# A change to a kernel

A Trainium2 kernel in Tile. Each change is traced through the code before it is run; then its result is given, and at the end why.

## The inputs

From the reference program:

~~~python
D_MODEL = 1024
BATCH = 1
SEQ = 1024
DEPTH = 2
HEAD_DIM = 64
SB_HEADS = 8
SB_WIDTH = SB_HEADS * HEAD_DIM
NSA_HEADS = 8
NSA_KV_HEADS = 2
NSA_GROUP = NSA_HEADS // NSA_KV_HEADS
NSA_WIDTH = NSA_HEADS * HEAD_DIM
NSA_KV_WIDTH = NSA_KV_HEADS * HEAD_DIM
CMP_LEN = 32
CMP_STRIDE = 16
CMP_HIDDEN = 128
SLC_BLOCK = 64
SLC_TOPK = 8
WINDOW = 256
Q_BLOCK = 128
ROPE_THETA = 10000.0
EPS = 1e-6
NEG = -1e30
FORCE = 1e4
IN_SIZES = (SB_WIDTH, SB_WIDTH, SB_WIDTH, SB_WIDTH,
            NSA_WIDTH, NSA_KV_WIDTH, NSA_KV_WIDTH, NSA_KV_WIDTH, NSA_KV_WIDTH, NSA_KV_WIDTH, NSA_KV_WIDTH,
            NSA_WIDTH, 3 * NSA_HEADS, D_MODEL, D_MODEL)
N_IN = sum(IN_SIZES)
kernel_name = "hybrid_stickbreaking_nsa_adaln"
_drawn_inputs = setup_inputs
def setup_inputs(seed: int = 0) -> dict:
    key = jax.random.key(seed)
    ks = jax.random.split(key, 24)
    L, D, d = DEPTH, D_MODEL, HEAD_DIM
    nrm = lambda k, shape, s: jax.random.normal(k, shape, jnp.float32) * s
    return {
        "x": nrm(ks[0], (BATCH, SEQ, D), 1.0),
        "c": nrm(ks[1], (BATCH, D), 1.0),
        "ada_w": nrm(ks[2], (L, D, 3 * D), 0.5 * D ** -0.5),
        "ada_b": nrm(ks[3], (L, 3 * D), 0.01),
        "norm_g": 1.0 + nrm(ks[4], (L, D), 0.02),
        "w_in": nrm(ks[5], (L, D, N_IN), D ** -0.5),
        "q_norm_g": 1.0 + nrm(ks[6], (L, d), 0.02),
        "kc_norm_g": 1.0 + nrm(ks[7], (L, d), 0.02),
        "ks_norm_g": 1.0 + nrm(ks[8], (L, d), 0.02),
        "kw_norm_g": 1.0 + nrm(ks[9], (L, d), 0.02),
        "cmp_pe_k": nrm(ks[10], (L, CMP_LEN, d), 0.1),
        "cmp_w1_k": nrm(ks[11], (L, CMP_LEN * d, CMP_HIDDEN), (CMP_LEN * d) ** -0.5),
        "cmp_w2_k": nrm(ks[12], (L, CMP_HIDDEN, d), CMP_HIDDEN ** -0.5),
        "cmp_pe_v": nrm(ks[13], (L, CMP_LEN, d), 0.1),
        "cmp_w1_v": nrm(ks[14], (L, CMP_LEN * d, CMP_HIDDEN), (CMP_LEN * d) ** -0.5),
        "cmp_w2_v": nrm(ks[15], (L, CMP_HIDDEN, d), CMP_HIDDEN ** -0.5),
        "w_proj_a": nrm(ks[16], (L, SB_WIDTH, D), SB_WIDTH ** -0.5),
        "w_proj_b": nrm(ks[17], (L, NSA_WIDTH, D), NSA_WIDTH ** -0.5),
        "w_out": nrm(ks[18], (L, D, D), D ** -0.5),
    }
def setup_inputs(seed=0):
    import zlib
    import numpy as np
    out = dict(_drawn_inputs(seed))
    spreads = {}
    factors = {'ada_b': 8.0,
     'norm_g': 8.0,
     'q_norm_g': 8.0,
     'kc_norm_g': 8.0,
     'ks_norm_g': 8.0,
     'kw_norm_g': 8.0,
     'cmp_pe_k': 8.0,
     'cmp_w1_k': 5.159,
     'cmp_w2_k': 4.986,
     'cmp_pe_v': 8.0}
    for name, (base, spread) in spreads.items():
        noise = np.random.default_rng([zlib.crc32(name.encode()), seed]).standard_normal(out[name].shape)
        drawn = base * np.exp(spread * noise) if base else spread * noise
        out[name] = __import__('jax').numpy.asarray(drawn.astype(out[name].dtype))
    for name, factor in factors.items():
        out[name] = (out[name] * factor).astype(out[name].dtype)
    return out
~~~

## The kernel

This version passes the check below. Parts that the changes do not touch are left out, as marked.

~~~python
import numpy as np
import concourse.bass as bass
from concourse import mybir
F32 = mybir.dt.float32
F32R = mybir.dt.float32r
BF16 = mybir.dt.bfloat16
I32 = mybir.dt.int32
AF = mybir.ActivationFunctionType
ALU = mybir.AluOpType
AX = mybir.AxisListType
PSUM = bass.MemoryType.PSUM
DRAM = bass.MemoryType.DRAM
P = 128
S = 1024
D = 1024
KD = D // P
NT = S // P
HD = 64
NEG = -1e30
# ... lines 20 to 25 left out
def make_consts():
    parts = []
    def put(name, a):
# ... lines 29 to 31 left out
        parts.append(a)
    p = np.arange(P)
    put("ident", np.eye(P))
# ... lines 35 to 39 left out
    put("b_mask", np.concatenate([np.where(k > q, 0.0, NEG), zero, zero, zero, causal], axis=1))
# ... lines 41 to 46 left out
    add = np.where(j > cur, NEG, 0.0)
    add = np.where((j == 0) | (j == cur - 1), 1e4, add)
    add = np.where(j == cur, 2e4, add)
    put("imp_keep", np.where((j > cur) | (j == 0) | (j == cur - 1) | (j == cur), 0.0, 1.0))
    put("imp_add", add)
# ... lines 52 to 56 left out
    pos = np.arange(S).reshape(NT, P).T
# ... lines 58 to 62 left out
    put("sin_c", s)
    return np.ascontiguousarray(np.concatenate(parts, axis=1))
CONSTS = make_consts()
NMASK = CONST_COLS["cos"][0]
class Trunk:
    def __init__(self, tc, I, O, depth=2, dbg=None):
        self.tc, self.nc, self.I, self.O, self.depth = tc, tc.nc, I, O, depth
        self.dbg = dbg or {}
        self.n = 0
        self.fill = []
# ... lines 73 to 79 stand in the diff
        self.tail = 0.15
        self.rpd = 7.0
        self.nh0 = 6.0
        self.nhd = 2.5
        self.lag = 3
        self.wbufs = 4
        self.rawb = 3
        self.wb = 6
        self.trb = 3
        self.scb = 2
        self.adb = 5
    def tl(self, pool, shape, dt, tag, **k):
        self.n += 1
        return pool.tile(list(shape), dt, tag=tag, name=f"{tag}_{self.n}", **k)
    def cst(self, name):
        a, b = CONST_COLS[name]
        return self.consts[:, a - 2 * P:b - 2 * P]
    def load_consts(self):
        nc = self.nc
        nc.sync.dma_start(self.consts, self.I["consts"][:, 2 * P:NMASK])
        strict = self.tl(self.stage, [P, 512], F32, "sz")[:, :P]
        nc.sync.dma_start(strict, self.I["consts"][:, P:2 * P])
        nc.vector.tensor_copy(self.identb, self.ident)
        nc.vector.tensor_copy(self.mask["m_strict"], strict)
        nc.vector.tensor_copy(self.mask["m_causal"], self.cst("b_mask")[:, 512:640])
    def split(self, src, hi, lo):
        nc = self.nc
        nc.scalar.copy(hi, src)
        nc.vector.tensor_tensor(lo, src, hi.bitcast(F32), ALU.subtract)
    def rsqrt(self, pool, ss, n, inv, tag, on_pool=False):
# ... lines 110 to 114 left out
        nc.vector.tensor_scalar(v, ss, inv, EPS, ALU.mult, ALU.add)
        nc.vector.tensor_scalar(yi, v.bitcast(I32), 1, None, ALU.logical_shift_right)
        nc.vector.tensor_scalar(yi, yi, -1, 0x5F3759DF, ALU.mult, ALU.add)
        y = yi.bitcast(F32)
        for _ in range(3):
            if on_pool:
                nc.gpsimd.tensor_tensor(t, y, y, ALU.mult)
                nc.gpsimd.tensor_tensor(t, t, v, ALU.mult)
                nc.gpsimd.tensor_scalar(t, t, -0.5, 1.5, ALU.mult, ALU.add)
                nc.gpsimd.tensor_tensor(y, y, t, ALU.mult)
            else:
                nc.vector.tensor_tensor(t, y, y, ALU.mult)
                nc.vector.scalar_tensor_tensor(t, t, -0.5, v, ALU.mult, ALU.mult)
                nc.vector.scalar_tensor_tensor(y, t, 1.5, y, ALU.add, ALU.mult)
# ... lines 129 to 142 left out
    def split_raw(self, raw):
        n = raw.shape[2]
        w = self.tl(self.wpool, [P, 2, 2, 280], F32R, "w", bufs=self.wb)
# ... lines 146 to 149 left out
    def mm3_gen(self, ps, pairs, cost):
        nc = self.nc
        n = len(pairs)
        for x, ((lh, ll), (rh, rl)) in enumerate(pairs):
# ... lines 154 to 163 left out
    def n_pairs(self, w, t, act, ncols):
        hi, lo = act[t // 4]
        sl = slice(t % 4 * P, t % 4 * P + P)
# ... lines 167 to 169 left out
        ps = self.tl(self.pproj, [P, 512], F32, "proj", bufs=2)
# ... lines 171 to 173 left out
        ps = self.tl(self.pproj, [P, 512], F32, "proj", bufs=2)[:, :ncols]
        self.run_gen(self.mm3_gen(ps, self.n_pairs(w, t, act, ncols), 0.000417 * ncols))
        return ps
    def n_units(self, w, ts, act, ncols):
        ps = [self.tl(self.pproj, [P, 512], F32, "proj", bufs=2)[:, :ncols] for _ in ts]
        gens = [self.mm3_gen(p, self.n_pairs(w, t, act, ncols), 0.000417 * ncols) for p, t in zip(ps, ts)]
        for g in gens:
            for _ in range(3 * KD - 3):
# ... lines 182 to 185 left out
    def tick(self, us):
        self.clock += us
        while self.later and self.later[0][0] <= self.clock:
            self.later.pop(0)[2]()
    def defer(self, us, f):
        self.seq += 1
        self.later.append((self.clock + us, self.seq, f))
# ... lines 193 to 208 left out
    def pump(self, us):
        self.debt += us
# ... lines 211 to 219 left out
    def drain_fill(self, kind=None):
        while any(kind in (None, k) for k, _ in self.fill):
            self.run_gen(self.fill.pop(0)[1])
        self.debt = 0.0
    def run_jobs(self, jobs):
        for n in range(len(jobs) + 1):
            B = jobs[n - 1][1] if n else []
            A = jobs[n][0] if n < len(jobs) else []
            us = jobs[n - 1][2] if n else self.start_us
            merged = []
            for x in range(max(len(A), len(B))):
                merged += A[x:x + 1] + B[x:x + 1]
            for f in merged:
                f()
                self.pump(us * (1 - self.tail) / len(merged))
            self.pump(us * self.tail)
    def run(self):
        tc, nc, I = self.tc, self.nc, self.I
        with tc.tile_pool(name="const", bufs=1) as cp, \
# ... lines 239 to 248 left out
            self.ident = self.tl(cp, [P, P], F32, "ident")
# ... lines 250 to 260 left out
            for l in range(self.depth):
                dst = self.O["out"] if l == self.depth - 1 else self.tl(self.dram, [S, D], F32, f"x{l + 1}")
                act = self.layer(l, act, xsrc, dst)
                xsrc = dst
    def vectors(self, pool, l):
# ... lines 266 to 272 left out
        pt = self.tl(self.ptr, [P, 512], F32, "tr", bufs=self.trb)
        nc.tensor.transpose(pt[:, 0:n], rows, self.ident[0:n, 0:n])
        cols = self.tl(pool, [P, 32], F32, "vcols")
        nc.vector.tensor_copy(cols[:, 0:n], pt[:, 0:n])
# ... lines 277 to 280 left out
    def mod_part(self, pool, l, part, sc, tag, steps):
        nc = self.nc
        acc = self.tl(pool, [P, D], F32, tag, bufs=1)
        def step(k):
# ... lines 285 to 288 left out
            else:
                nc.vector.scalar_tensor_tensor(acc, a, sc[:, k:k + 1], acc, ALU.mult, ALU.add)
        for k in range(KD):
            steps.append(lambda k=k: step(k))
        return acc
    def mod_cols(self, acc, pool=None, tag="proj", bufs=2, k0=0, k1=KD):
        ps = self.tl(pool or self.pproj, [P, 512], F32, tag, bufs=bufs)
        for k in range(k0, k1):
            self.nc.tensor.matmul(ps[:, k:k + 1], acc[:, k * P:(k + 1) * P], self.ones[:, 0:1], start=True, stop=True)
        return ps[:, 0:KD]
    def mod_ab(self, l, pool, steps):
        nc, I = self.nc, self.I
        sc = self.sc
        B = self.tl(self.lay, [P, KD], F32, "Bcol", bufs=2)
        A = self.tl(self.lay, [P, KD], F32, "Acol", bufs=2)
        ab, gn = self.vectors(pool, l)
        self.mods[l] = (A, B)
        def fin(part, ps):
            if part == 1:
                nc.vector.scalar_tensor_tensor(A, ps, 1.0, ab[:, 1], ALU.add, ALU.add)
                nc.vector.tensor_tensor(A, A, gn, ALU.mult)
            else:
                nc.vector.tensor_tensor(B, ps, ab[:, 0], ALU.add)
# ... lines 312 to 316 left out
    def mod_gate(self, l, pool, steps):
# ... lines 318 to 322 left out
        def rows():
            for h in range(2):
                ps = self.tl(self.pproj, [P, 512], F32, "proj", bufs=2)
                nc.tensor.matmul(ps, self.ones, acc[:, h * 512:(h + 1) * 512], start=True, stop=True)
                nc.vector.tensor_tensor(gate[:, h * 512:(h + 1) * 512], ps, gate[:, h * 512:(h + 1) * 512], ALU.add)
# ... lines 328 to 342 left out
        ps = self.tl(self.ptr, [P, 512], F32, "tr", bufs=self.trb)
# ... lines 344 to 346 left out
    def modulate(self, pool, src, a, b, hi, lo, bufs=2, on_scalar=False):
# ... lines 348 to 356 left out
    def norm_first(self):
        tc, nc, I = self.tc, self.nc, self.I
        rope = self.open_rope(0)
        with tc.tile_pool(name="norm0", bufs=1, reuse_waits="tile") as pool:
            A = self.tl(self.lay, [P, KD], F32, "Acol", bufs=2)
            B = self.tl(self.lay, [P, KD], F32, "Bcol", bufs=2)
# ... lines 363 to 376 left out
            def add(part, k0, k1):
# ... lines 378 to 469 left out
    def norm_half(self, l, pool, x4, half):
        nc = self.nc
        A, B = self.mods[l]
# ... lines 473 to 516 left out
    def rope_raw(self, pool, ps, rt, t, kinds, ss, tag, bufs):
# ... lines 518 to 526 left out
        for kd in range(kinds):
            h = slice(kd * per, (kd + 1) * per)
            A = rt[:, 0, t, kd:kd + 1].to_broadcast([P, per, HD])
            nc.vector.tensor_tensor(t2[:, h], x[:, h], A, ALU.mult)
            for o in range(2):
                B = rt[:, 1, t, kd:kd + 1, o * 32:o * 32 + 32].to_broadcast([P, per, 32])
# ... lines 533 to 537 left out
    def compress_in(self, ps, half, xs):
        st = self.pair()
# ... lines 540 to 562 left out
    def compress(self, pool, l, kv, xs, then):
# ... lines 564 to 567 left out
        nc.sync.dma_start(w2, I["cmp_w2_" + kv][l])
        pt = self.tl(self.ptr, [P, 512], F32, "tr", bufs=self.trb)
        nc.tensor.transpose(pt[:, 0:16], pe, self.ident[0:16, 0:16])
        pv = pt[:, 0:16].rearrange("p (n j) -> p j n", j=8)
        self.split(pv, xs[:, 0, :, 2, 0:2], xs[:, 1, :, 2, 0:2])
        def hidden():
            ws = self.take()
            ps = self.tl(self.pav, [P, 512], F32, "av", bufs=1)[:, 0:192]
            pairs = []
            for j in range(16):
                a, b = j // 4, j % 4
                c = (b % 2) * P
                pairs.append(((ws[a][:, 0, b // 2, c:c + P], ws[a][:, 1, b // 2, c:c + P]),
# ... lines 581 to 586 left out
            nc.vector.tensor_scalar(u, ps[:, 0:128], bias, None, ALU.add)
            nc.scalar.activation(sg, u, AF.Sigmoid)
            nc.vector.tensor_tensor(u, u, sg, ALU.mult)
            def out():
                po = self.tl(self.pav, [P, 512], F32, "av", bufs=1)[:, 0:64]
# ... lines 592 to 595 left out
    def early(self, l, act):
# ... lines 597 to 600 left out
        with tc.tile_pool(name=f"mod{l}", bufs=1, side="right", reuse_waits="tile") as mods:
            pool = early.__enter__()
            rtk, rtq, rtc = self.rope
            nc.gpsimd.memset(self.VCS.bitcast(F32), 0.0)
            w = None if self.first else self.take()
            xs = []
            for u in range(2):
# ... lines 608 to 610 left out
                xs.append(x)
# ... lines 612 to 615 left out
            def qk_unit(w, kinds, rt, row0):
                for th in range(2):
                    ss = self.tl(pool, [P, 16], F32, "rpss", bufs=2)
                    raw = []
                    for x in range(4):
                        t = th * 4 + x
                        ps = self.n_unit(w, t, act, 256)
                        raw.append(self.rope_raw(pool, ps, rt, t, kinds, ss[:, x * 4:x * 4 + 4], "rp", 6))
                    r = self.rsqrt(pool, ss, 16, 1.0 / HD, "rp")
                    for x in range(4):
                        nc.vector.tensor_tensor(raw[x], raw[x],
                                                r[:, x * 4:x * 4 + 4].unsqueeze(2).to_broadcast([P, 4, HD]), ALU.mult)
                    def store(raw=raw, th=th):
                        for tp in range(2):
                            pt = self.tl(self.ptr, [P, 512], F32, "tr", bufs=self.trb)
                            for pr in range(2):
                                for x in range(2):
                                    nc.tensor.transpose(
                                        pt[:, pr * 256 + x * P:pr * 256 + x * P + P],
                                        raw[tp * 2 + x][:, pr * 2:pr * 2 + 2].rearrange("p a b -> p (a b)"), self.ident)
                            st = self.pair()
                            self.split(pt, st[:, 0], st[:, 1])
                            c = (th * 2 + tp) * 256
                            for a in range(2):
                                r = row0 + a * P
                                nc.sync.dma_start(QK[:, r:r + P, c:c + 256].rearrange("l p t -> p l t"),
                                                  st[:, :, a * 256:a * 256 + 256].bitcast(F32))
# ... lines 643 to 645 left out
            def got_k(pk):
# ... lines 647 to 652 left out
                def store():
                    pt = self.tl(self.ptr, [P, 512], F32, "tr", bufs=self.trb)
                    nc.tensor.transpose(pt[:, 0:P], R.rearrange("p a b -> p (a b)"), self.ident)
                    self.split(pt[:, 0:P], self.KCS[:, 0], self.KCS[:, 1])
                self.defer(6.0, store)
            def got_v(pv):
                vv = self.tl(pool, [P, 2, HD], F32R, "vv")
                self.split(pv, vv[:, 0], vv[:, 1])
                for g in range(2):
                    for par in range(2):
                        nc.sync.dma_start(self.VCS[par * 64:par * 64 + 64, g, par, :].bitcast(F32),
# ... lines 664 to 666 left out
            for t in range(NT):
                ps = self.n_unit(w, t, act, 280)
                self.store_v(ps, t, 8)
                nc.scalar.activation(self.G[:, t, :], ps[:, 256:280], AF.Sigmoid)
# ... lines 671 to 675 left out
            for z in range(4):
# ... lines 677 to 682 left out
                for u in range(2):
                    for half in range(2):
                        ps = self.t_unit(w, u, half, act)
                        s = self.tl(self.stage, [P, 512], F32, "sz")
# ... lines 687 to 696 left out
                        self.z_store = nc.sync.dma_start(self.SZ[r0:r0 + P, half * 512:half * 512 + 512], s)
                if z == 0:
# ... lines 699 to 703 left out
                    self.kv, self.qs, self.qkv = {}, {}, {}
                    loads = self.nsa_first()
            for _ in loads:
# ... lines 707 to 710 left out
    def store_v(self, ps, t, h0):
# ... lines 712 to 715 left out
        nc.sync.dma_start(self.VD[t * P:(t + 1) * P, h0:h0 + 4, :], vt.bitcast(F32))
    def load_stack_k(self, pool, row, tag="kk"):
        nc = self.nc
        k = self.tl(pool, [P, 2, S], F32R, tag)
# ... lines 720 to 727 left out
    def scores(self, q, k, c0, c1, masks):
        nc = self.nc
        n = c1 - c0
        ps = self.tl(self.psc, [P, 512], F32, "sc", bufs=self.scb)[:, :n]
        nc.tensor.matmul(ps, q, k[:, 0, c0:c1], start=True, stop=False)
        nc.tensor.matmul(ps, q, k[:, 1, c0:c1], start=False, stop=not masks)
        for x, (c, m) in enumerate(masks):
# ... lines 735 to 737 left out
    def transposed(self, pool, blocks):
        nc = self.nc
        pt = self.tl(self.ptr, [P, 512], F32, "tr", bufs=self.trb)
        for x, b in enumerate(blocks):
            if b is not None:
                nc.tensor.transpose(pt[:, x * P:x * P + P], b, self.ident)
        hi = self.tl(pool, [P, 512], F32R, "wh", bufs=self.wbufs)
        lo = self.tl(pool, [P, 512], F32R, "wl", bufs=self.wbufs)
        live = [x for x, b in enumerate(blocks) if b is not None]
        runs = []
        for x in live:
            if runs and runs[-1][1] == x:
                runs[-1][1] = x + 1
            else:
                runs.append([x, x + 1])
        for a, b in runs:
            self.split(pt[:, a * P:b * P], hi[:, a * P:b * P], lo[:, a * P:b * P])
        return hi, lo
    def av(self, ps, items, first, last):
        nc = self.nc
        n = len(items)
        for x, (lhsT, hi, lo, (a, b), (c, d)) in enumerate(items):
            nc.tensor.matmul(ps[:, c:d], lhsT, hi[:, a:b], start=(first and x == 0), stop=False, skip_group_check=True)
            nc.tensor.matmul(ps[:, c:d], lhsT, lo[:, a:b], start=False, stop=(last and x == n - 1),
                             skip_group_check=True)
    def finish_pair(self, pool, o, row, m, gate_row):
        nc = self.nc
        sz = self.tl(pool, [P, 256], F32, "szl", bufs=1)
        nc.sync.dma_start(sz, self.SZ[gate_row:gate_row + P, m * 256:m * 256 + 256])
        nc.vector.tensor_tensor(o, o, sz, ALU.mult)
        nc.sync.dma_start(self.AD[row:row + P, m * 256:m * 256 + 256], o)
    def merge(self, pool, ps, o, par):
        nc = self.nc
        a = par * 64
        b = 64 - a
        t = self.tl(pool, [P, 256], F32, "mt", bufs=1)
        nc.scalar.copy(t[a:a + 64], ps[b:b + 64, 0:256])
        nc.vector.tensor_tensor(o[a:a + 64], ps[a:a + 64, 0:256], t[a:a + 64], ALU.add)
    def nsa_load_kv(self, g):
        if g < 2:
            pool = self.kvq_pool
            self.kv[g] = (self.load_stack_k(pool, 1536 + g * 64), self.load_stack_k(pool, 1664 + g * 64),
                          self.load_v(pool, 8 + g), self.load_v(pool, 10 + g))
    def nsa_first(self):
# ... lines 782 to 790 left out
        self.kv[0] = (ks, kw, vs, self.load_v(pool, 10))
        yield
    def nsa_load_q(self, n):
# ... lines 794 to 802 left out
        self.qs[n] = q
# ... lines 804 to 806 left out
    def sb_load(self, head):
# ... lines 808 to 811 left out
        q = self.tl(self.kvq_pool, [P, S], F32R, "q")
        for hl in range(2):
            self.nc.scalar.dma_start(q[hl * 64:hl * 64 + 64].bitcast(F32), self.QK[hl, head * 64:head * 64 + 64, :])
        self.qkv[head] = (q, k, v)
    def nsa(self, l):
        tc, nc = self.tc, self.nc
        with tc.tile_pool(name=f"nsa{l}", bufs=2, reuse_waits="tile") as pool:
            kv, qs, cmp = self.kv, self.qs, {}
            load_kv, load_q = self.nsa_load_kv, self.nsa_load_q
            def cmp_job(n):
                g, m = n // 4, n % 4
                st = {"sel": [None, None], "pg": [None, None]}
# ... lines 824 to 857 stand in the diff
        i = 2 * m + x
        nn = 8 * (i + 1)
        ps = self.tl(self.psc, [P, 512], F32, "sc", bufs=self.scb)[:, 0:8 * nn].rearrange("p (h l n) -> p h l n", h=4, l=2)
        for h in range(4):
            nc.tensor.matmul(ps[:, h], q[:, h, x * P:x * P + P], self.KCS[:, :, g * 64:g * 64 + nn],
                             start=True, stop=True)
        mk = self.cst("m_cmp")[:, 64 - 8 * i:64 - 8 * i + nn]
        s = self.tl(pool, [P, 4, nn], F32, "cs", bufs=1)
        mx = self.tl(pool, [P, 4], F32, "cmx")
        rs = self.tl(pool, [P, 4], F32, "crs")
        nc.vector.tensor_tensor(s, ps[:, :, 0], mk.unsqueeze(1).to_broadcast([P, 4, nn]), ALU.add)
        nc.vector.tensor_tensor(s, ps[:, :, 1], s, ALU.add)
        nc.vector.tensor_reduce(mx, s, AX.X, ALU.max)
        nc.vector.tensor_tensor(s, s, mx.unsqueeze(2).to_broadcast([P, 4, nn]), ALU.subtract)
        nc.scalar.activation(s, s, AF.Exp)
        nc.vector.tensor_reduce(rs, s, AX.X, ALU.add)
# ... lines 874 to 898 stand in the diff
    def nsa_select(self, pool, i, p, nn):
        nc = self.nc
        im = self.tl(pool, [P, 72], F32, "im", bufs=1)
        nc.gpsimd.memset(im, 0.0)
        nc.vector.tensor_reduce(im[:, 1:1 + nn], p.rearrange("p h n -> p n h"), AX.X, ALU.add)
        b = self.tl(pool, [P, 16], F32, "ib")
        nc.vector.tensor_reduce(b, im[:, 1:65].rearrange("p (j r) -> p j r", r=4), AX.X, ALU.add)
        nc.vector.tensor_tensor(b, b, im[:, 0:64:4], ALU.add)
        a = (i - 4) * 16
        nc.vector.tensor_tensor(b, b, self.cst("imp_keep")[:, a:a + 16], ALU.mult)
        nc.vector.tensor_tensor(b, b, self.cst("imp_add")[:, a:a + 16], ALU.add)
        top = self.tl(pool, [P, 8], F32, "itop")
        nc.vector.max(top, b)
        rep = self.tl(pool, [P, 16], F32, "irep")
        nc.vector.match_replace(rep, top, b, -2e30)
# ... lines 914 to 994 stand in the diff
            if a < m:
                stages.append((
                    lambda a=a: [es()[x][:, kt * P:kt * P + P] for kt in (2 * a, 2 * a + 1) for x in range(2)],
                    lambda a=a: [(v()[:, 2 * a, :], (0, 256), (0, 256)), (v()[:, 2 * a + 1, :], (256, 512), (0, 256))]))
            else:
                k = 2 * a * P
                stages.append((
                    lambda k=k: [es()[0][:, k:k + P], es()[1][:, k:k + P], es()[1][:, k + P:k + 2 * P]],
                    lambda a=a: [(v()[:, 2 * a, :], (0, 256), (0, 256)),
                                 (v()[:, 2 * a + 1, :], (256, 384), (128, 256))]))
        return stages
    def pipeline(self, pool, stages, ps, first):
        tr = {}
        n = len(stages)
        def t(a):
            tr[a] = self.transposed(pool, stages[a][0]())
        def c(a):
            hi, lo = tr.pop(a)
            self.av(ps(), [(v, hi, lo, r, o) for v, r, o in stages[a][1]()], first and a == 0, a == n - 1)
        out = []
        g = self.lag
        for a in range(n + g):
            if a < n:
                out.append(lambda a=a: t(a))
            if a >= g:
                out.append(lambda a=a: c(a - g))
        return out
    def sb(self, l):
        tc, nc = self.tc, self.nc
        with tc.tile_pool(name=f"sb{l}", bufs=2, reuse_waits="tile") as pool:
            qkv = self.qkv
            def job(head, m, st):
                hs = {}
                A, B = [], []
                for x in range(2):
                    A += self.sb_scores(pool, m, x, lambda: qkv[head], hs)
                def begin():
                    if m == 0:
                        self.sb_load(head + 1)
                    hs["ps"] = self.tl(self.pav, [P, 512], F32, "av", bufs=1)
                bursts = self.pipeline(pool, self.av_stages(pool, m, lambda: (hs["e", 0], hs["e", 1]),
                                                            lambda: qkv[head][2]), lambda: hs["ps"], True)
                B.append(lambda: (begin(), bursts[0]()))
                B += bursts[1:]
                def fin():
                    if head % 2 == 0:
                        st[m] = self.tl(pool, [P, 256], F32, f"o{m}", bufs=1)
                    self.merge(pool, hs["ps"], st[m], head % 2)
                    if head % 2 == 1:
                        self.finish_pair(pool, st[m], head // 2 * 128, m, 512 + head // 2 * 128)
                B.append(fin)
                return A, B, self.sb_us[m]
            jobs = []
            st = {}
            for head in range(8):
                for m in range(4):
                    jobs.append(job(head, m, st))
            self.run_jobs(jobs)
    def sb_scores(self, pool, m, x, qkv, hs):
        nc = self.nc
        i = 2 * m + x
        nk = (i + 1) * P
        def chunk(c0):
            q, k, _ = qkv()
            if c0 == 0:
                hs["e", x] = self.tl(pool, [P, S], F32, "E", bufs=4)
                hs["c", x] = self.tl(pool, [P, S + 8], F32, "C", bufs=3)
                nc.gpsimd.memset(hs["c", x][:, nk:nk + 1], 1.0)
            e, c = hs["e", x], hs["c", x]
            c1 = min(nk, c0 + 512)
            ps = self.scores(q[:, i * P:i * P + P], k, c0, c1, [(i * P, "m_strict")] if c1 == nk else [])
            nc.scalar.activation(c[:, c0:c1], ps, AF.Sigmoid, scale=-(HD ** -0.5))
            nc.scalar.activation(e[:, c0:c1], ps, AF.Sigmoid, scale=HD ** -0.5)
            if c1 == nk:
                rev = c[:, nk - 1::-1]
                nc.vector.tensor_tensor_scan(rev, rev, rev, 1.0, ALU.mult, ALU.bypass)
                nc.vector.tensor_tensor(e[:, 0:nk], e[:, 0:nk], c[:, 1:nk + 1], ALU.mult)
        return [lambda c0=c0: chunk(c0) for c0 in range(0, nk, 512)]
    def queue_projections(self, l, act):
        nc = self.nc
        def t_group(what, r0):
            w = self.take()
            for u in range(2):
                for half in range(2):
                    ps = self.tl(self.pproj, [P, 512], F32, "proj", bufs=2)
                    yield from self.mm3_gen(ps, self.t_pairs(w, u, half, act), 0.213)
                    r = slice(r0 + u * P, r0 + u * P + P)
                    c = slice(half * 512, half * 512 + 512)
# ... lines 1083 to 1086 left out
                    else:
                        s = self.tl(self.stage, [P, 512], F32, "sz")
                        nc.scalar.copy(s, ps)
                        nc.sync.dma_start(self.MD[r, c], s)
        def v_group(h0):
            w = self.take()
            for t in range(NT):
                ps = self.tl(self.pproj, [P, 512], F32, "proj", bufs=2)[:, 0:256]
                yield from self.mm3_gen(ps, self.n_pairs(w, t, act, 256), 0.107)
                self.store_v(ps, t, h0)
        for a in range(2):
            self.fill += [("sb", t_group("qk", 512 + a * 256)), ("sb", t_group("qk", a * 256)), ("sb", v_group(a * 4))]
        for a in range(8):
            self.fill.append(("gate", t_group("m", a * 256)))
    def plan_layer(self, l):
# ... lines 1102 to 1107 left out
        def kv(c0, gates):
            def f(kc):
                r = [(win[:, kc:kc + 2, c0:c0 + 512].rearrange("p k (s c) -> p k s c", c=256)[:, :, :, 0:128],
                      0, 256, 128)]
                if gates:
                    r.append((win[:, kc:kc + 2, NG:NG + 24], 256, 280, 0))
                return r
            return lambda: self.load_group(f, 280 if gates else 256)
# ... lines 1116 to 1123 left out
        p = [raw(KC) if l == 0 else cols(KC), kv(KS, False), kv(VS, True), lambda: self.w1_group(l, "k"), cols(NQ),
# ... lines 1125 to 1129 left out
        for _ in range(1 if l == self.depth - 1 else 2):
            p += [proj(c * 256) for c in range(4)] + [outp(c * 256) for c in range(4)]
        self.plan += p
    def output(self, l, xsrc, dst):
# ... lines 1134 to 1136 left out
        def load(half):
            hi, lo = ab[half]
            steps = []
            for k0, k1 in ((4, 8), (0, 3), (3, 4)):
                nc.gpsimd.dma_start(lo[:, k0:k1, :].bitcast(F32), self.AD[k0 * P:k1 * P, half * 512:half * 512 + 512]
                                    .rearrange("(k p) t -> p k t", p=P))
                steps += [lambda k=k: self.split(lo[:, k].bitcast(F32), hi[:, k], lo[:, k]) for k in range(k0, k1)]
# ... lines 1144 to 1149 left out
        with tc.tile_pool(name=f"out{l}", bufs=1, reuse_waits="tile") as pool:
            for halves in ([(0, 1)] if last else [(0,), (1,)]):
# ... lines 1152 to 1171 left out
                for c in range(4):
# ... lines 1173 to 1175 left out
                    for half in halves:
                        for t4 in range(4):
# ... lines 1178 to 1185 left out
                            done = nc.vector.tensor_tensor(o, r, xr, ALU.add)
# ... lines 1187 to 1190 left out
                if rope:
                    for _ in rope:
                        pass
                    rope = None
                if not last:
                    nxt.append(self.norm_half(l + 1, pool, x4, halves[0]))
            self.flush()
        return nxt
    def y_unit(self, pool, w, u, half, ab, r0, y, ku, steps):
        nc = self.nc
        t = []
        for x, ks in ((1, range(4, 8)), (0, range(0, 4))):
# ... lines 1203 to 1211 left out
            t.append(gt)
        nc.vector.tensor_tensor(t[0], t[0], t[1], ALU.add)
        self.split(t[0], y[0][:, ku], y[1][:, ku])
    def layer(self, l, act, xsrc, dst):
        self.QK = self.tl(self.dram, [2, 1792, S], F32, f"QK{l}")
        self.VD = self.tl(self.dram, [S, 12, P], F32, f"VD{l}")
        self.SZ = self.tl(self.dram, [1024, S], F32, f"SZ{l}")
        self.MD = self.tl(self.dram, [2048, S], F32, f"MD{l}")
        self.AD = self.tl(self.dram, [1024, S], F32, f"AD{l}")
        self.G = self.tl(self.lay, [P, NT, 24], F32, "G")
        self.KCS = self.tl(self.lay, [P, 2, P], F32R, "KCS")
        self.VCS = self.tl(self.lay, [P, 2, 2, P], F32R, "VCS")
# ... lines 1224 to 1229 left out
        return self.output(l, xsrc, dst)
_INS = ["x", "c", "ada_w", "ada_b", "norm_g", "w_in", "q_norm_g", "kc_norm_g", "ks_norm_g", "kw_norm_g",
        "cmp_pe_k", "cmp_w1_k", "cmp_w2_k", "cmp_pe_v", "cmp_w1_v", "cmp_w2_v", "w_proj_a", "w_proj_b", "w_out"]
def build(nc, arrays):
    import concourse.tile as tile
    aps = {k: nc.dram_tensor(f"in_{k}", a.shape, mybir.dt.from_np(a.dtype), kind="ExternalInput").ap()
           for k, a in arrays.items()}
    out = nc.dram_tensor("out_0", (S, D), F32, kind="ExternalOutput").ap()
    with tile.TileContext(nc) as tc:
        Trunk(tc, aps, {"out": out}, depth=arrays["w_in"].shape[0]).run()
# ... lines 1240 to 1246 stand in the diff
    build(nc, arrays)
    r = run_bass_kernel_spmd(nc, [{f"in_{k}": a for k, a in arrays.items()}], core_ids=[0])
    return r.results[0]["out_0"].reshape(1, S, D)
~~~

## The check

Each version is built for the chip and then run in the instruction-level simulator with its race detector on. The run must end, and the outputs must be finite and agree with the reference within bounds. A version can fail by a data race, a semaphore race, a deadlock, NaN or inf, wrong values, a read of memory that it has not written, or a refusal by the build. The simulator fills memory that was never written with NaN and refuses most reads of bytes that still belong to an earlier tile. Tile gives a tile its slot at its first write; tiles of one tag take their slots in the order in which the code first writes them, while other ready work may be reordered; a deadlock over slots is found when the kernel is built.

## Change 1, to the kernel above

~~~diff
--- before.py
+++ after.py
@@ -73,7 +73,7 @@
         self.debt = 0.0
         self.clock, self.seq, self.later = 0.0, 0, []
         self.plan, self.at, self.loaded = [], 0, {}
-        self.nsa_us = (1.97, 4.16, 5.85, 7.05)
+        self.nsa_us = (1.5, 2.4, 3.85, 4.5, 5.6, 6.1, 6.85, 7.3)
         self.sb_us = (1.34, 2.87, 4.77, 6.04)
         self.cmp_us = 1.48
         self.start_us = 3.0
@@ -824,34 +824,34 @@
                 cmp[n] = st
                 return ([lambda x=x: self.nsa_cmp(pool, g, m, x, qs[n], st) for x in range(2)],
                         [lambda: None] * 2 + [lambda: self.nsa_cmp_t(pool, st)], self.cmp_us)
-            def head_job(n, h, st):
+            def pair_job(n, hp, x, st):
                 g, m = n // 4, n % 4
                 hs = {}
                 A, B = [], []
-                if h == 0:
+                if hp == 0 and x == 0:
                     A.append(lambda: load_q(n + 1))
-                if m == 3 and h == 3:
+                if m == 3 and hp == 1 and x == 1:
                     A.append(lambda: load_kv(g + 1) if g == 0 else self.sb_first())
-                for x in range(2):
-                    A += self.nsa_scores(pool, g, m, h, x, lambda: qs[n], lambda: kv[g], cmp[n], hs)
-                B.append(lambda: self.nsa_scale(pool, g, m, h, hs, cmp[n]))
-                B += self.nsa_av(pool, g, m, h, lambda: kv[g], cmp[n], hs)
+                for r in range(2):
+                    A += self.nsa_scores(pool, g, m, hp * 2 + r, r, x, lambda: qs[n], lambda: kv[g], cmp[n], hs)
+                B.append(lambda: self.nsa_scale(pool, g, m, hp, x, hs))
+                B += self.nsa_av(pool, g, m, hp, x, lambda: kv[g], cmp[n], hs)
                 def fin():
-                    if h % 2 == 0:
-                        st["o"] = self.tl(pool, [P, 256], F32, "o")
-                    self.merge(pool, hs["ps"], st["o"], h % 2)
-                    if h % 2 == 1:
-                        hd = g * 4 + h - 1
-                        self.finish_pair(pool, st["o"], 512 + hd * 64, m, hd * 64)
+                    if x == 0:
+                        st["o"] = self.tl(pool, [64, 2, 256], F32, "o")
+                    self.nsa_merge(pool, hs["ps"], st["o"][:, :, x * P:x * P + P])
+                    if x == 1:
+                        self.nsa_finish(pool, st["o"], g * 4 + hp * 2, m)
                 B.append(fin)
-                return A, B, self.nsa_us[m]
+                return A, B, self.nsa_us[2 * m + x]
             jobs = [cmp_job(0)]
             for n in range(8):
-                st = {}
-                for h in range(4):
-                    if h == 2 and n + 1 < 8:
-                        jobs.append(cmp_job(n + 1))
-                    jobs.append(head_job(n, h, st))
+                for hp in range(2):
+                    st = {}
+                    for x in range(2):
+                        if hp == 1 and x == 0 and n + 1 < 8:
+                            jobs.append(cmp_job(n + 1))
+                        jobs.append(pair_job(n, hp, x, st))
             self.run_jobs(jobs)
     def nsa_cmp(self, pool, g, m, x, q, st):
         nc = self.nc
@@ -874,25 +874,29 @@
         nc.vector.reciprocal(rs, rs)
         if i == 0:
             nc.vector.tensor_tensor(s, s, self.cst("v_cmp").unsqueeze(1).to_broadcast([P, 4, 8]), ALU.mult)
-        pg = self.tl(pool, [P, 4, 64], F32, "cpg")
+        pg = self.tl(pool, [P, 2, 2, 64], F32, "cpg")
         if nn < 64:
-            nc.vector.memset(pg[:, :, nn:64], 0.0)
+            nc.vector.memset(pg[:, :, :, nn:64], 0.0)
+        pr = pg.rearrange("p r h n -> p h r n")[:, :, :, 0:nn]
+        sr = s.rearrange("p (h r) n -> p h r n", r=2)
+        def wide(f):
+            return f.rearrange("p (h r) -> p h r", r=2).unsqueeze(3).to_broadcast([P, 2, 2, nn])
         gates = self.G[:, i, g * 4:g * 4 + 4]
         if i >= 4:
             nc.vector.tensor_tensor(s, s, rs.unsqueeze(2).to_broadcast([P, 4, nn]), ALU.mult)
             st["sel"][x] = self.nsa_select(pool, i, s, nn)
-            nc.vector.tensor_tensor(pg[:, :, 0:nn], s, gates.unsqueeze(2).to_broadcast([P, 4, nn]), ALU.mult)
+            nc.vector.tensor_tensor(pr, sr, wide(gates), ALU.mult)
         else:
             gr = self.tl(pool, [P, 4], F32, "cgr")
             nc.vector.tensor_tensor(gr, rs, gates, ALU.mult)
-            nc.vector.tensor_tensor(pg[:, :, 0:nn], s, gr.unsqueeze(2).to_broadcast([P, 4, nn]), ALU.mult)
+            nc.vector.tensor_tensor(pr, sr, wide(gr), ALU.mult)
         st["pg"][x] = pg
     def nsa_cmp_t(self, pool, st):
         pt = self.tl(self.ptr, [P, 512], F32, "tr", bufs=self.trb)
         for x in range(2):
-            for hp in range(2):
-                self.nc.tensor.transpose(pt[:, hp * 256 + x * P:hp * 256 + x * P + P],
-                                         st["pg"][x][:, hp * 2:hp * 2 + 2].rearrange("p a b -> p (a b)"), self.ident)
+            for r in range(2):
+                self.nc.tensor.transpose(pt[:, x * 256 + r * P:x * 256 + r * P + P],
+                                         st["pg"][x][:, r].rearrange("p a b -> p (a b)"), self.ident)
         st["ch"] = self.tl(pool, [P, 512], F32R, "ch")
         st["cl"] = self.tl(pool, [P, 512], F32R, "cl")
         self.split(pt, st["ch"], st["cl"])
@@ -914,81 +918,93 @@
         nc.vector.tensor_tensor(rep, rep, b, ALU.is_equal)
         nc.vector.tensor_scalar(rep, rep, NEG, None, ALU.mult)
         return rep
-    def nsa_scores(self, pool, g, m, h, x, q, kv, cm, hs):
+    def nsa_scores(self, pool, g, m, h, r, x, q, kv, cm, hs):
         nc = self.nc
         i = 2 * m + x
         nk = (i + 1) * P
         k0 = max(0, i - 2) * P
         n = nk - k0
         def begin():
-            hs["e", x] = self.tl(pool, [P, S], F32, "E", bufs=4)
-            hs["w", x] = self.tl(pool, [P, 384], F32, "ew", bufs=4)
-            hs["mx", x] = self.tl(pool, [P, 3], F32, "mx", bufs=4)
-            if x == 0:
+            hs["e", r] = self.tl(pool, [P, S], F32, "E", bufs=4)
+            hs["w", r] = self.tl(pool, [P, 384], F32, "ew", bufs=4)
+            hs["mx", r] = self.tl(pool, [P, 3], F32, "mx", bufs=4)
+            if r == 0:
                 hs["rs"] = self.tl(pool, [P, 2, 2], F32, "rs")
             return q()[:, h, x * P:x * P + P]
         def row():
             qt = begin()
             ps = self.scores(qt, kv()[0], 0, nk, [])
-            nc.vector.tensor_tensor_reduce(hs["e", x][:, 0:nk], ps, self.cst("b_mask")[:, 640 - nk:640], -1.0, 3e38,
-                                           ALU.add, ALU.min, hs["mx", x][:, 1:2])
+            nc.vector.tensor_tensor_reduce(hs["e", r][:, 0:nk], ps, self.cst("b_mask")[:, 640 - nk:640], -1.0, 3e38,
+                                           ALU.add, ALU.min, hs["mx", r][:, 1:2])
         def half(c):
             qt = begin() if c == 0 else q()[:, h, x * P:x * P + P]
             c1 = min(nk, c * 512 + 512)
             b = c1 - c * 512
-            mx = hs["mx", x]
+            mx = hs["mx", r]
             ps = self.scores(qt, kv()[0], c * 512, c1, [(i * P, "m_causal")] if c == 1 else [])
             bias = cm["sel"][x][:, c * 8:c * 8 + b // 64].unsqueeze(2).to_broadcast([P, b // 64, 64])
             nc.vector.tensor_tensor_reduce(
-                hs["e", x][:, c * 512:c1].rearrange("p (a b) -> p a b", b=64),
+                hs["e", r][:, c * 512:c1].rearrange("p (a b) -> p a b", b=64),
                 ps.rearrange("p (a b) -> p a b", b=64), bias, -1.0,
                 3e38 if c == 0 else mx[:, 0:1], ALU.add, ALU.min, mx[:, c:c + 1])
         def win():
-            e, ew, mx, rs = hs["e", x], hs["w", x], hs["mx", x], hs["rs"]
+            e, ew, mx, rs = hs["e", r], hs["w", r], hs["mx", r], hs["rs"]
             ps = self.scores(q()[:, h, x * P:x * P + P], kv()[1], k0, nk, [])
             mask = self.cst("b_mask").rearrange("p (a b) -> p a b", b=P)
             nc.vector.tensor_tensor_reduce(
                 ew[:, 0:n].rearrange("p (a b) -> p a b", b=P), ps.rearrange("p (a b) -> p a b", b=P),
                 mask[:, 0:5:2] if n == 384 else mask[:, 5 - n // P:5], -1.0, 3e38, ALU.add, ALU.min, mx[:, 2:3])
             nc.scalar.activation(e[:, 0:nk], e[:, 0:nk], AF.Exp, bias=mx[:, 1:2], scale=-1.0,
-                                 accum_out=rs[:, 0, x:x + 1])
+                                 accum_out=rs[:, 0, r:r + 1])
             nc.scalar.activation(ew[:, 0:n], ew[:, 0:n], AF.Exp, bias=mx[:, 2:3], scale=-1.0,
-                                 accum_out=rs[:, 1, x:x + 1])
+                                 accum_out=rs[:, 1, r:r + 1])
         return ([row] if i < 4 else [lambda: half(0), lambda: half(1)]) + [win]
-    def nsa_scale(self, pool, g, m, h, hs, cm):
-        nc = self.nc
+    def nsa_scale(self, pool, g, m, hp, x, hs):
+        nc = self.nc
+        i = 2 * m + x
         f = self.tl(pool, [P, 2, 2], F32, "f")
         nc.vector.reciprocal(f, hs["rs"])
-        gates = self.G[:, 2 * m:2 * m + 2, :].rearrange("p i (b h) -> p b i h", h=8)[:, 1:3, :, g * 4 + h]
+        h0 = g * 4 + hp * 2
+        gates = self.G[:, i, :].rearrange("p (b h) -> p b h", h=8)[:, 1:3, h0:h0 + 2]
         nc.vector.tensor_tensor(f, f, gates, ALU.mult)
-        for x in range(2):
-            nk = (2 * m + x + 1) * P
-            n = min(nk, 384)
-            e, ew = hs["e", x], hs["w", x]
-            nc.vector.tensor_scalar(e[:, 0:nk], e[:, 0:nk], f[:, 0, x:x + 1], None, ALU.mult)
-            nc.scalar.mul(ew[:, 0:n], ew[:, 0:n], f[:, 1, x:x + 1])
+        nk = (i + 1) * P
+        n = min(nk, 384)
+        for r in range(2):
+            e, ew = hs["e", r], hs["w", r]
+            nc.vector.tensor_scalar(e[:, 0:nk], e[:, 0:nk], f[:, 0, r:r + 1], None, ALU.mult)
+            nc.scalar.mul(ew[:, 0:n], ew[:, 0:n], f[:, 1, r:r + 1])
         hs["ps"] = self.tl(self.pav, [P, 512], F32, "av", bufs=1)
-    def nsa_cmp_av(self, g, h, hs, cm):
-        c = (h // 2) * 256
-        self.av(hs["ps"], [(self.VCS[:, g, h % 2, :], cm["ch"], cm["cl"], (c, c + 256), (0, 256))], False, False)
-    def nsa_av(self, pool, g, m, h, kv, cm, hs):
-        stages = self.av_stages(pool, m, lambda: (hs["e", 0], hs["e", 1]), lambda: kv()[2])
-        def wb(kt, x):
-            i = 2 * m + x
-            k0 = max(0, i - 2)
-            return hs["w", x][:, (kt - k0) * P:(kt - k0) * P + P]
-        if m > 0:
-            a = 2 * m
-            stages.append((lambda: [wb(a - 1, 0), wb(a - 1, 1), wb(a, 0), wb(a, 1)],
-                           lambda: [(kv()[3][:, a - 1, :], (0, 256), (0, 256)), (kv()[3][:, a, :], (256, 512), (0, 256))]))
-            stages.append((lambda: [wb(a - 2, 0), wb(a + 1, 1)],
-                           lambda: [(kv()[3][:, a - 2, :], (0, 128), (0, 128)),
-                                    (kv()[3][:, a + 1, :], (128, 256), (128, 256))]))
-        else:
-            stages.append((lambda: [wb(0, 0), wb(0, 1), wb(1, 1)],
-                           lambda: [(kv()[3][:, 0, :], (0, 256), (0, 256)), (kv()[3][:, 1, :], (256, 384), (128, 256))]))
+    def nsa_cmp_av(self, g, hp, x, hs, cm):
+        c = x * 256
+        self.av(hs["ps"], [(self.VCS[:, g, hp, :], cm["ch"], cm["cl"], (c, c + 256), (0, 256))], False, False)
+    def nsa_av(self, pool, g, m, hp, x, kv, cm, hs):
+        i = 2 * m + x
+        k0 = max(0, i - 2)
+        units = [("e", 2, kt, kt) for kt in range(i + 1)] + [("w", 3, kt, kt - k0) for kt in range(k0, i + 1)]
+        stages = []
+        n = 2 if i else 1
+        for a in range(0, len(units), n):
+            us = units[a:a + n]
+            stages.append((
+                lambda us=us: [hs[w, r][:, c * P:c * P + P] for w, _, _, c in us for r in range(2)],
+                lambda us=us: [(kv()[v][:, kt, :], (y * 256, y * 256 + 256), (0, 256))
+                               for y, (_, v, kt, _) in enumerate(us)]))
         bursts = self.pipeline(pool, stages, lambda: hs["ps"], True)
-        return bursts[:-1] + [lambda: (self.nsa_cmp_av(g, h, hs, cm), bursts[-1]())]
+        return bursts[:-1] + [lambda: (self.nsa_cmp_av(g, hp, x, hs, cm), bursts[-1]())]
+    def nsa_merge(self, pool, ps, o):
+        nc = self.nc
+        t = self.tl(pool, [64, 256], F32, "mt", bufs=1)
+        nc.scalar.copy(t, ps[64:128, 0:256])
+        nc.vector.tensor_tensor(o, ps[0:64, 0:256].rearrange("p (h t) -> p h t", h=2),
+                                t.rearrange("p (h t) -> p h t", h=2), ALU.add)
+    def nsa_finish(self, pool, o, hd, m):
+        nc = self.nc
+        sz = self.tl(pool, [64, 2, 256], F32, "szl", bufs=1)
+        c = slice(m * 256, m * 256 + 256)
+        r = hd * 64
+        nc.sync.dma_start(sz, self.SZ[r:r + P, c].rearrange("(h d) t -> d h t", d=64))
+        nc.vector.tensor_tensor(o, o, sz, ALU.mult)
+        nc.sync.dma_start(self.AD[512 + r:512 + r + P, c].rearrange("(h d) t -> d h t", d=64), o)
     def av_stages(self, pool, m, es, v):
         stages = []
         for a in range(m + 1):
@@ -1240,7 +1256,7 @@
 def kernel(**inputs):
     import concourse.bacc as bacc
     from concourse.bass_utils import run_bass_kernel_spmd
-    nc = bacc.Bacc("TRN2", target_bir_lowering=False, num_devices=1)
+    nc = bacc.Bacc("TRN2", target_bir_lowering=False, num_devices=1, dynamic_dma_scratch_size=8192)
     arrays = {k: np.ascontiguousarray(inputs[k]) for k in _INS}
     arrays["x"] = arrays["x"].reshape(S, D)
     arrays["consts"] = CONSTS
~~~

### Trace

1. Hunks in order.
 - `nsa_us`: 4 entries become 8.
 - `nsa()`: `head_job` becomes `pair_job(n, hp, x, st)`, covering one query tile with two heads r. Its tags include E, ew, mx, rs, o and av.
 - `nsa_cmp`: `cpg` goes from [P,4,64] to [P,2,2,64], with 4-dim views.
 - `nsa_cmp_t`: transposes write columns x*256 + r*128.
 - `nsa_scores`: `hs` keys change from x to r.
 - `nsa_scale`: the gate slice changes.
 - `nsa_cmp_av` and `nsa_av`: new units and columns.
 - `nsa_merge` and `nsa_finish` are new: `mt` [64,256], `szl` [64,2,256], `o` [64,2,256].
 - `Bacc`: `dynamic_dma_scratch_size=8192`.

2. `nsa_us`. Is any index out of range? The index is `2 * m + x`, 0 to 7, into 8 entries. The old jobs for one g sum to 4 × 19.03 = 76.1; the new ones to 2 × 38.1 = 76.2. The fill is pumped at nearly the same total.

3. Job list. n=0: cmp(0), (0,0,0), (0,0,1), cmp(1), (0,1,0), (0,1,1). `cmp[n]` is evaluated when a job is constructed. cmp_job(0) precedes the first pair, and cmp_job(n+1) precedes all pairs of n+1, so the key exists. `load_q(n+1)` is in A of (n,0,0), before cmp(n+1) reads `qs[n + 1]`. `load_kv` sits in the last job of m=3, as the fourth head did. B of (3,1,1) still reads `kv[g]` with g=0, a separate dictionary entry. The last job (7,1,1) calls `sb_first`; its lines are left out, but its position among the jobs is unchanged.

4. Slots across jobs. E, ew and mx take two tiles per job with bufs=4. While A of job j writes two, B of job j-1 reads the other two; those of j-2 were finished one iteration earlier. `rs` is one tile per job with two slots, created only at `if r == 0`. Both r use the same `hs["rs"]`, and r=0 comes first in A. No cycle.

5. Can `irep` (two slots) deadlock? cmp(n+1) makes two `irep` tiles while sel(n,0) and sel(n,1) are still read by (n,1,0) and (n,1,1). `match_replace(rep, ...)` must wait for those reads. Do those reads depend on the new rep? They need `sc`, E, `mx`, `q`, the keys and the old sel, not the new rep. The new `pg` needs `s` and gates, not rep. `im` is freed once b has been formed, and b(n+1,0) and b(n+1,1) fit the two `ib` slots, so `cs` moves on to x=1 and `nsa_cmp_t` can take its `tr` slot. The scheduler may run the ready score work first, so rep(n+1,0) gets its slot after the (n,1,0) scores and rep(n+1,1) after (n,1,1). No cycle closes.

6. `cpg`. Which head lands where? `sr` splits head = h*2 + r. `pr` is `pg` permuted so that pg[:, r, h, n] receives head 2h+r. `wide` splits the four gates likewise. Shapes are [P,2,2,nn] on all three operands; strides of pr are h 64, r 128, n 1, giving three free dims. The Trainium skill describes the tensor_tensor layout as three 3-D patterns, with partitions carried apart from the free steps, so it fits. Coverage: 0:nn is written for all r and h, and nn:64 is cleared for nn < 64; at i=7 nn=64 covers everything.

7. `nsa_cmp_t`. `st["pg"][x][:, r]` is [P,2,64], contiguous, and transposes to partitions hp*64 + n. Columns are x=0,r=0: 0; r=1: 128; x=1: 256 and 384. All 512 are written before `self.split(pt, ...)`. `VCS[:, g, hp, :]` is zero outside rows hp*64 to +64 by the memset, and its DMA fills `VCS[par * 64:par * 64 + 64, g, par, :]`. Old use was par = h%2 with odd heads in the upper half; the new use is par = hp with pair 1 in the upper half, matching the new `pg`. `c = x * 256` picks tile x, and 256 columns give r=0, then r=1.

8. Scores. `q()[:, h, x * P:x * P + P]` with h = hp*2 + r. `cm["sel"][x]` is per query tile and shared by heads. `mx` is keyed by r; `win` reads entries 1 and 2. For i<4 `row` writes entry 1; for i≥4 half(0) writes 0 and half(1) writes 1. All are written before use.

9. `nsa_scale`. `rs[:, 0, r]` is the selected branch and `rs[:, 1, r]` the window. `self.G[:, i, :]` viewed [P,3,8], sliced `[:, 1:3, h0:h0 + 2]`, gives [branch, r], the order of `f`. e is scaled by f[:,0,r] over nk, ew by f[:,1,r] over n. For i=7: nk=1024, n=384, as written by the scores.

10. `nsa_av` trips. i=0: units e0, w0, with n=1, so two stages of 256 columns. i=1: e0,e1,w0,w1 in two stages. i=3: four e and three w (k0=1) make 7 units, four stages, the last with one unit. i=7: eight e and three w (k0=5) make 11 units, six stages. Window columns are `kt - k0` in 0 to 2. V indices 2 and 3 are vs and vw in the `kv` tuple.

11. Would the compressed product be wiped by start=True? It runs just before `bursts[-1]`. With one stage it would precede the start matmul. For i=0, `n = 2 if i else 1` makes two stages: the bursts are t0, t1, c0, c1, and the compressed product falls between c0 and c1. For larger i it is always after c0. The first matmul spans ps columns 0:256, so every column that later accumulates gets its bit; the skill's whole-bank clear happens once per tile. The final matmul of the last burst carries stop.

12. `transposed`. Two units give blocks [u0 r0, u0 r1, u1 r0, u1 r1], and `(y * 256, y * 256 + 256)` reads them. A single unit splits only 0:256 and reads only 0:256, so no unwritten part of hi/lo is touched. Outstanding hi/lo pairs are at most 4 (lag 3 plus the current one) against `wbufs` 4, and each c(a-3) depends on tiles already made.

13. `nsa_merge`. `t` on partitions 0-63 takes ps[64:128]; `merge` with par 0 had the same partition move. The add has one PSUM input and one SBUF input, each starting at partition 0, so neither the skill's one-PSUM-input rule nor its quadrant rule is met. ps columns r*128+t become `o[:, r, x*128+t]`. Both x halves are written by x=1's fin, before the product with `sz`. `st` is fresh per hp, outside the x loop, so the halves share one `o`.

14. `nsa_finish`. The DRAM view of rows r to r+128 as d h t is [64,2,256] with a contiguous last dim; the SBUF side takes partitions from dim 0, as the skill requires. hd = g*4 + hp*2, so `SZ` rows hd*64 and `AD` rows 512 + hd*64 match the old arguments. g=1, hp=1 ends at row 1024, within `AD`.

15. Space. `o` grows 1 KiB in each of two slots and `szl` 1 KiB: 3 KiB in all. The scratch argument gives up 8 KiB of the skill's 16 KiB carveout. Can the smaller ring starve a Pool DMA? The largest printed one, `lo[:, 4:8]`, moves 512 rows of 2 KiB, about 32 data descriptors per engine plus one. At 16 B each that is about 528 B against 8192 B per partition. Pool DMAs on left-out lines cannot be counted. Old `merge`, `finish_pair` and `av_stages` remain for `sb`.

16. Weighing. No fault follows from the printed lines. The riskiest new access is the compressed matmul at i=0, which a single-stage pipeline would erase; `n = 2 if i else 1` closes it. The remaining uncertainty is the smaller scratch and the three-free-dim operands. The forecast is that the version runs to the end with matching values.

Verdict before the run: it passes the check (chance of passing: 87 in 100).

### Result

The version passed the check. It also gave the right result on a Trainium2 chip.

## Why change 1 passed

A near version read memory that it had not written, or went out of bounds:

~~~text
RuntimeError: Attempt to read data for psum tensor av_524_3155 (id: 106) accessed memory that's potentially conflicting with
  - av_332_2020 (line 93, 
~~~

From that version to this one:

~~~diff
--- before.py
+++ after.py
@@ -983,6 +983,7 @@
         units = [("e", 2, kt, kt) for kt in range(i + 1)] + [("w", 3, kt, kt - k0) for kt in range(k0, i + 1)]
         stages = []
-        for a in range(0, len(units), 2):
-            us = units[a:a + 2]
+        n = 2 if i else 1
+        for a in range(0, len(units), n):
+            us = units[a:a + n]
             stages.append((
                 lambda us=us: [hs[w, r][:, c * P:c * P + P] for w, _, _, c in us for r in range(2)],
~~~

The riskiest place is query tile i=0. Its units are e0 and w0. `pipeline` marks only stage 0's first matmul as start, and `nsa_av` issues `nsa_cmp_av`, with `first` False, just before `bursts[-1]`.

With the near version's fixed step of 2, i=0 has one stage and the bursts are t0, c0. The compressed product then becomes the first matmul into a fresh `av` tile, with start=False. It accumulates onto bytes that still belong to an earlier tile, which fits the message: a read for `av_524_3155` conflicting with `av_332_2020`. The message does not name the instruction, but the differing lines change only i=0, and there this matmul is the only access that reads the new `av` tile before a start matmul has written it.

`n = 2 if i else 1` gives two stages, so the order is t0, t1, c0, compressed, c1. c0 starts columns 0:256 before anything adds to them. From i=1 on there are at least 4 units, hence two or more stages.

The PSUM skill page states the deciding rule. A matmul without `first_mm` adds where the bit is set, and a later `first_mm` clears the bits and overwrites. On a chip the near version would therefore likely lose tile 0's compressed term to c0's start (not run). In the old kernel `av_stages` plus the window stages gave at least two stages even at m=0.

The trace in hindsight. The forecast was right. Step 11 decided it: "a single-stage pipeline would erase" the compressed product (step 16's wording), and the bursts t0, t1, c0, c1 recount correctly. The sums 76.1 and 76.2, the 7 and 11 units, and the 3 KiB of growth recount. The near run adds what the trace did not say: the checker stops at the early accumulating read itself, before any erased value could show. The result settles the doubts about the three-free-dim operands and about the smaller scratch for this kernel, including on the chip. Step 3 on `sb_first` and step 15 on the uncounted Pool DMAs rested on left-out lines.

To carry over. When stages of an accumulation are regrouped and another product is inserted before the last burst, count the stages for the smallest trip and check that the start matmul still comes before the inserted one.
